# A change to a kernel

A Trainium2 kernel in Tile. Each change is traced through the code before it is run; then its result is given, and at the end why.

## The inputs

From the reference program:

~~~python
D_MODEL = 1024
BATCH = 1
SEQ = 256
DEPTH = 2
N_MIXERS = 2
N_RG_LAYERS = (DEPTH + 1) // 2
N_NSA_LAYERS = DEPTH // 2
RMS_EPS = 1e-6
D_FF = 4 * D_MODEL
D_RNN = D_MODEL
RG_BLOCKS = 4
RG_BLOCK_W = D_RNN // RG_BLOCKS
CONV_W = 4
RG_C = 8.0
N_HEADS = 16
HEAD_DIM = D_MODEL // N_HEADS
N_KV_GROUPS = 4
HEADS_PER_GROUP = N_HEADS // N_KV_GROUPS
CMP_LEN = 32
CMP_STRIDE = 16
CMP_RATIO = CMP_LEN // CMP_STRIDE
SLC_LEN = 64
N_SELECT = 16
WINDOW = 512
Q_BLOCK = 128
Q_COLS = N_HEADS * HEAD_DIM
KV_COLS = N_KV_GROUPS * HEAD_DIM
GATE_COLS = 3 * N_HEADS
NSA_IN_COLS = Q_COLS + 6 * KV_COLS + GATE_COLS
ALIBI_MAX = 8.0
NEG_INF = -1e30
FORCE_BONUS = 1e4
CHUNK = 64
N_A = DEPTH // 2
N_B = DEPTH - N_A
ALPHA = (2.0 * DEPTH) ** 0.25
BETA = (8.0 * DEPTH) ** -0.25
A_HEAD_DIM = 64
A_HEADS = D_MODEL // A_HEAD_DIM
LORA_W = 64
LORA_A = 64
LORA_G = 128
GN_EPS = 64e-5
B_HEAD_DIM = 64
B_HEADS = D_MODEL // (2 * B_HEAD_DIM)
SUBLN_EPS = 1e-5
REL_BUCKETS = 32
REL_MAX_DIST = 128
def setup_inputs(seed=0):
    out = dict(first_inputs(seed))
    for name, value in second_inputs(seed + 1).items():
        if name != "x":
            out[name + "_2"] = value
    return out
def setup_inputs(seed=0):
    import zlib
    import numpy as np
    out = dict(_drawn_inputs(seed))
    spreads = {}
    factors = {'norm_mix': 4.052,
     'norm_final': 2.861,
     'rg_b_a': 8.0,
     'rg_b_x': 8.0,
     'nsa_b_gate': 51.377,
     'nsa_pe_k': 60.474,
     'nsa_pe_v': 39.862,
     'a_w1_2': 5.345,
     'a_w2_2': 5.247,
     'a_a0_2': 6.697,
     'a_lnx_g_2': 16.612,
     'a_lnx_b_2': 44.118,
     'b_lam_2': 3.976,
     'b_subln_g_2': 5.523,
     'norm_ffn': 3.864}
    for name, (base, spread) in spreads.items():
        noise = np.random.default_rng([zlib.crc32(name.encode()), seed]).standard_normal(out[name].shape)
        drawn = base * np.exp(spread * noise) if base else spread * noise
        out[name] = __import__('jax').numpy.asarray(drawn.astype(out[name].dtype))
    for name, factor in factors.items():
        out[name] = (out[name] * factor).astype(out[name].dtype)
    return out
~~~

## The kernel

This version passes the check below. Parts that the changes do not touch are left out, as marked.

~~~python
import math
from contextlib import ExitStack
import concourse.bass as bass
import concourse.tile as tile
from concourse import mybir
from concourse.masks import make_identity
from concourse._compat import with_exitstack
F32 = mybir.dt.float32
F32R = mybir.dt.float32r
AF = mybir.ActivationFunctionType
ALU = mybir.AluOpType
AX = mybir.AxisListType
PSUM = bass.MemoryType.PSUM
P = 128
D = 1024
NT = D // P
# ... lines 17 to 19 left out
_VECS = [
    ("norm_mix0", 8), ("norm_ffn0", 8), ("norm_mix1", 8), ("norm_ffn1", 8), ("norm_final", 8),
    ("conv_w", 32), ("conv_b", 8), ("b_a", 8), ("b_x", 8), ("lam", 8),
    ("b_gate", 1), ("mu", 48), ("w0", 8), ("a0", 8), ("k_k", 8), ("k_a", 8), ("r_k", 8),
# ... lines 24 to 33 left out
NA, SC = 8, range(8)
# ... lines 35 to 40 left out
LAMBDA_INIT = 0.8 - 0.6 * math.exp(-0.3)
DECAY = math.exp(-0.5)
# ... lines 43 to 52 left out
class Net:
    def __init__(self, ctx, tc, T):
        self.ctx, self.tc, self.nc, self.T = ctx, tc, tc.nc, T
# ... lines 56 to 81 left out
    def v(self, name, j):
        o, w = _VOFF[name]
        return self.vec[:, o + j : o + j + 1]
# ... lines 85 to 97 left out
        return self.ps.tile([P, 512], F32, tag="bank", name="bank")
    def chain(self, *ops):
        last = {}
        for op in ops:
            e = op.ins.engine
            if e in last:
                self.tc.add_manual_dep(op.ins, last[e].name,
                                       mybir.DependencyInfo(mybir.DependencyClass.NoSync, mybir.DependencyReason.DATA),
                                       reason="issue order")
# ... lines 107 to 109 left out
        bank = self.bank()
# ... lines 111 to 134 left out
    def mm3(self, out, w, cols, xh, xl, start, stop):
        mm = self.nc.tensor.matmul
        wh, wl = w[0][:, cols], w[1][:, cols]
        mm(out, lhsT=wh, rhs=xh, start=start, stop=False, skip_group_check=True)
        mm(out, lhsT=wh, rhs=xl, start=False, stop=False, skip_group_check=True)
        mm(out, lhsT=wl, rhs=xh, start=False, stop=stop, skip_group_check=True)
    def pair(self, src, xh, xl, w=None, late=False, between=None):
        bank = self.bank()
# ... lines 143 to 150 left out
    def add_pair(self, bank, w, xh, xl, ks, late=False):
        xh, xl = self.ktiles(xh), self.ktiles(xl)
        wh, wl = w
        terms = [(0, wh, xh), (1, wh, xl), (2, wl, xh)]
        order = [(k, m, t) for k in ks for m in range(2) for t in terms]
        if late:
            order.sort(key=lambda o: o[2][0] == 1)
        left = [len(order) // 2] * 2
        for i, (k, m, (_, a, x)) in enumerate(order):
# ... lines 160 to 164 left out
    def stream(self, srcs, w=None, urgent=(), shared={}, after={}):
        srcs = list(enumerate(srcs))
        w = w or self.weights(srcs.pop(0)[1])
        while w:
            nxt = None
            if srcs:
                n, src = srcs.pop(0)
                with self.tc.high_priority() if n in urgent else ExitStack():
                    nxt = self.weights(src, shared.get(n), after=after.get(n, ()),
                                       copy=self.nc.vector if n in urgent else None)
            yield w
            w = nxt
    def split(self, src, hi, lo, eng=None):
        return (self.nc.scalar.activation(hi, src, AF.Copy),
                (eng or self.nc.vector).tensor_sub(lo, src, hi.bitcast(F32)))
    def split_all(self, X):
        hi, lo = self.B(F32R), self.B(F32R)
        for b in range(4):
            s = slice(2 * b, 2 * b + 2)
            self.split(X[:, s], hi[:, s], lo[:, s])
        return hi, lo
    def gain_split(self, X, j, g, hi, lo):
        nc = self.nc
        return [nc.scalar.activation(hi[:, j], X[:, j], AF.Copy, scale=self.v(g, j)),
                nc.vector.scalar_tensor_tensor(lo[:, j], X[:, j], self.v(g, j), hi[:, j].bitcast(F32),
                                               op0=ALU.mult, op1=ALU.subtract)]
# ... lines 191 to 198 left out
        bank = self.bank()
# ... lines 200 to 202 left out
    def inverse_rms(self, bank, eps=None):
# ... lines 204 to 206 left out
        self.fence2 = (nc.scalar.activation(sd, bank[:, :S], AF.Sqrt, bias=eps if eps is not None else self.eps_rms),
                       nc.vector.reciprocal(rb[:, 0], sd))
        return rb.to_broadcast([P, 2, S]), rb
    def load(self, g=None, src=None):
# ... lines 211 to 213 left out
        if src is not None:
            w = self.raw.tile([P, 2048], F32, tag="raw", name="raw")
            wh = self.hi.tile([P, 2048], F32R, tag="hi", name="whi")
            wl = self.lo.tile([P, 2048], F32R, tag="lo", name="wlo")
# ... lines 218 to 227 left out
        for b in range(4):
# ... lines 229 to 231 left out
            self.split(w[:, c], wh[:, c], wl[:, c], nc.vector if b == 3 else nc.gpsimd)
        for b in range(4):
            self.square_acc(X, b, acc)
        return X, (hi, lo, acc), (wh, wl)
# ... lines 236 to 274 left out
    def warm(self, f, after):
        t = self.mid.tile([1, 1], F32, tag="warm", name="warm", bufs=1)
        return self.nc.scalar.activation(t, after, f, scale=0.0)
    def layer_norm(self, X, l, n, srcs=None):
        split = srcs is not None
# ... lines 280 to 298 left out
        def add(n, src, first=False, last=False):
            return mm(sums[n], lhsT=self.ones, rhs=src, start=first, stop=last, skip_group_check=True)
        def take(i, bank):
# ... lines 302 to 304 left out
            if i == 0:
                Y, spare = self.B(), self.B()
                ad, aq = spare[:, 0:2], spare[:, 2:4]
                if split:
                    w0 = self.weights(srcs[0])
                nc.vector.scalar_tensor_tensor(Y[:, s], X[:, s], ALPHA, bank, op0=ALU.mult, op1=ALU.add)
                if split:
# ... lines 312 to 318 left out
                self.chain(nc.scalar.activation(pivot, sums[0], AF.Copy, scale=4.0),
                           nc.scalar.activation(Y[:, 6:8], X[:, 6:8], AF.Copy, scale=ALPHA))
                for t in pairs[1:3]:
                    nc.vector.scalar_tensor_tensor(Y[:, t], X[:, t], ALPHA, wide(pivot), op0=ALU.mult, op1=ALU.subtract)
# ... lines 323 to 325 left out
            elif i < 3:
# ... lines 327 to 331 left out
                if i == 2:
                    nc.vector.tensor_add(ad[:, 0], ad[:, 0], ad[:, 1])
                    on_pool.append(nc.gpsimd.tensor_add(aq[:, 0], aq[:, 0], aq[:, 1]))
                    if split:
# ... lines 336 to 344 left out
            if split:
# ... lines 346 to 350 left out
        def end():
            if split:
# ... lines 353 to 355 left out
            add(0, ad[:, 0], first=True)
            for j in range(2):
                add(0, Y[:, 6 + j], last=j == 1)
            add(1, aq[:, 0], first=True)
            for j in range(2):
                add(1, sq[:, j], last=j == 1)
            if split:
# ... lines 363 to 376 left out
            if split:
# ... lines 378 to 380 left out
            do(nc.scalar.activation(sd, sd, AF.Sqrt, bias=self.eps_ln))
# ... lines 382 to 384 left out
            if split:
                on_pool.extend(self.cut_lo(w, h, nc.gpsimd) for w, h in ((w1, 1), (w2, 0), (w2, 1)))
            rb = self.mid.tile([P, S], F32, tag="rb", name="rb", bufs=2)
            if split:
                lo = self.B(F32R)
                cs = [spare[:, (4 + j) % 7] for j in range(NT)]
                def shift(j):
                    do(nc.scalar.activation(cs[j], sd, AF.Copy, scale=self.v(b, j)))
                shift(0)
                do(nc.vector.reciprocal(rb, sd))
                fix = self.M(tag="sq", bufs=2)[0:64]
                do(nc.scalar.activation(fix[0:32, 1], copy[0:32], AF.Copy, scale=-1.0))
# ... lines 397 to 399 left out
                for j in range(NT):
                    do(nc.vector.scalar_tensor_tensor(Y[:, j], Y[:, j], self.v(g, j), cs[j], op0=ALU.mult, op1=ALU.add))
# ... lines 402 to 421 left out
            do(nc.vector.reciprocal(rb, sd))
            for s in pairs:
                do(nc.vector.tensor_mul(Y[:, s], Y[:, s], wide(rb)))
                j = s.start
                nc.scalar.activation(Y[:, j], Y[:, j], AF.Identity, scale=self.v(g, j), bias=self.v(b, j))
                j += 1
                do(nc.vector.tensor_scalar(Y[:, j], Y[:, j], self.v(g, j), self.v(b, j), op0=ALU.mult, op1=ALU.add))
# ... lines 429 to 431 left out
    def mlp_core(self, xh, xl, up, down, acc=None, rb=None, first=None, take=None, more=False):
# ... lines 433 to 436 left out
        def part(c, w, uh, ul, b, by_tile=False):
            order = [(kt, 2 * b + i) for kt in range(2) for i in range(2)]
            if by_tile:
                order.sort(key=lambda t: t[1])
            for kt, m in order:
# ... lines 442 to 444 left out
        def hidden(bank, after=()):
            u = self.M(tag="t")
            uh, ul = self.M(F32R, tag="uh", bufs=2), self.M(F32R, tag="ul", bufs=2)
            ops = (nc.vector.scalar_tensor_tensor(u, bank, 0.0, rb, op0=ALU.max, op1=ALU.mult),
                   nc.scalar.activation(u, u, AF.Square), *self.split(u, uh, ul))
# ... lines 450 to 479 left out
    def lru_const(self):
# ... lines 481 to 486 left out
        nc.scalar.activation(y, y, AF.Exp, scale=-1.0)
        nc.vector.tensor_scalar_add(z, y, 2.0)
        nc.vector.reciprocal(z, z)
        nc.vector.tensor_mul(z, z, y)
        nc.vector.tensor_mul(z2, z, z)
        nc.vector.tensor_scalar(acc, z2, 1.0 / 19, 1.0 / 17, op0=ALU.mult, op1=ALU.add)
# ... lines 493 to 496 left out
        nc.vector.tensor_scalar(z, lam, -1.0, 0.0, op0=ALU.mult, op1=ALU.max)
        nc.vector.scalar_tensor_tensor(acc, acc, 2.0, z, op0=ALU.mult, op1=ALU.add)
        nc.vector.tensor_scalar_mul(cv, acc, -8.0)
        self.lru_c = cv
    def rglru(self, hi, lo, acc, w0):
        nc, T = self.nc, self.T
        sm = self.sm
# ... lines 504 to 508 left out
        def conv(q):
# ... lines 510 to 516 left out
            for j in (2 * q, 2 * q + 1):
                nc.scalar.activation(xb[:, j], cpad[:, j, 3:], AF.Identity, scale=tap(3, j), bias=self.v("conv_b", j))
            for j in (2 * q, 2 * q + 1):
                for n in range(3):
                    did.append(nc.vector.scalar_tensor_tensor(xb[:, j], cpad[:, j, n : n + S], tap(n, j), xb[:, j],
                                                              op0=ALU.mult, op1=ALU.add))
            dve.extend(did)
            self.split(xb[:, s], xbh[:, s], xbl[:, s])
        def gate(q):
            for w, b, dst in ((wa, "b_a", r), (wx, "b_x", i)):
                bank = self.bank()
                for k in range(2):
                    for m in range(2):
                        c = q * 512 + k * 256 + m * P
                        self.mm3(bank[:, m * S : (m + 1) * S], w, slice(c, c + P),
                                 xbh[:, 2 * q + k], xbl[:, 2 * q + k], k == 0 and m == 0, k == 1)
                for m in range(2):
                    j = 2 * q + m
                    act.append(nc.scalar.activation(dst[:, j], bank[:, m * S : (m + 1) * S], AF.Sigmoid,
                                                    bias=self.v(b, j)))
            for j in (2 * q, 2 * q + 1):
                act.append(nc.scalar.activation(th[:, j], r[:, j], AF.Tanh, scale=self.lru_c[:, j : j + 1]))
        def scan():
            for q in range(4):
                for j in (2 * q, 2 * q + 1):
                    act.append(nc.scalar.activation(r[:, j], r[:, j], AF.Exp, scale=self.lru_c[:, j : j + 1]))
                s = pairs[q]
                a2 = self.M(tag="t")
                nc.gpsimd.tensor_mul(a2, r[:, s], r[:, s])
                nc.gpsimd.tensor_mul(i[:, s], i[:, s], xb[:, s])
                nc.vector.scalar_tensor_tensor(th[:, s], a2, 1.0, th[:, s], op0=ALU.add, op1=ALU.mult)
            for q in range(4):
                act.append(nc.scalar.activation(th[:, pairs[q]], th[:, pairs[q]], AF.Sqrt, scale=-1.0))
        def states(q):
            s = pairs[q]
            nc.vector.tensor_mul(i[:, s], i[:, s], th[:, s])
            for j in (2 * q, 2 * q + 1):
                nc.vector.tensor_tensor_scan(th[:, j], r[:, j], i[:, j], 0.0, op0=ALU.mult, op1=ALU.add)
        def branch(q):
            bank = self.pair(None, hi, lo, next(ws))
            nc.vector.tensor_mul(yg[:, pairs[q]], bank, rb)
        hh, hl = self.B(F32R), self.B(F32R)
        def gelu(q):
            act.append(nc.scalar.activation(yg[:, pairs[q]], yg[:, pairs[q]], AF.Gelu_apprx_tanh))
        def gated(q):
            s = pairs[q]
            nc.vector.tensor_mul(th[:, s], th[:, s], yg[:, s])
            self.split(th[:, s], hh[:, s], hl[:, s])
        act, dve = [], []
        pairs = [slice(2 * q, 2 * q + 2) for q in range(4)]
        ws = self.stream([T["rg_in"][n] for n in (0, 5, 6, 7)] + [T["rg_wa"], T["rg_wx"]]
                         + [T["rg_in"][n] for n in (1, 2, 3)] + [T["rg_out"][n] for n in range(4)], w0, (7, 8),
                         {**{n: (nc.vector, nc.gpsimd) for n in range(1, 7)}, 9: (nc.gpsimd, nc.gpsimd)})
        conv(0)
        self.rel_rows()
        self.lru_const()
        self.diff_lambda()
        branch(0)
        for q in (1, 2, 3):
            conv(q)
            if q == 1:
                act.append(self.warm(AF.Sigmoid, cpad[0:1, 2, 3:4]))
        wa, wx = next(ws), next(ws)
        for q in range(4):
            gate(q)
        scan()
        self.rel_spread()
        branch(1)
        branch(2)
        for q in range(4):
            states(q)
            if q == 1:
                branch(3)
            gelu(q)
            gated(q)
        self.chain(*act, *dve)
        out = [self.bank() for _ in range(4)]
        first = [next(ws), next(ws)]
        for ks in (range(6), range(6, NT)):
            for n in range(2):
                self.add_pair(out[n], first[n], hh, hl, ks)
        for n, w in enumerate(ws):
            self.add_pair(out[2 + n], w, hh, hl, range(NT))
# ... lines 600 to 605 stand in the diff
        def norm():
            nonlocal rb, rt
            rb, _ = self.rms(acc)
            bank = self.bank()
            for tt in range(2):
                for m in range(2):
                    mm(bank[:, tt : tt + 1], lhsT=acc[:, m, tt * P : (tt + 1) * P],
                       rhs=self.ones[:, 0:1], start=tt == 0 and m == 0, stop=m == 1, skip_group_check=True)
            rt = sm.tile([P, 2], F32, name="rt")
# ... lines 615 to 621 stand in the diff
            nc.gpsimd.memset(z[:, 4], 0.0)
            nc.scalar.dma_start(z[:, 4, 0:16], T[pe])
            for A in range(2):
                src = slice(64 * A, 64 * A + 64)
                for par in range(2):
                    nc.vector.tensor_mul(z[64 * par : 64 * par + 64, A:4:2], bank[src, :, par::2],
                                         rb[src, :, par::2])
            return z
        def compress(z, w1):
            bank = self.bank()
            o = bank[0:64, 0:75]
            for i in range(16):
# ... lines 634 to 650 stand in the diff
        def compress_k(hid):
            w2 = sm.tile([64, 2, 64], F32, name="w2k")
            for a in range(2):
                nc.scalar.dma_start(w2[:, a], T["nsa_w2k"])
            bank = self.bank()
            o = bank[:, 0:64].rearrange("p (g n) -> p g n", g=4)
            mm(o, lhsT=w2.rearrange("p a j -> p (a j)"), rhs=hid, start=True, stop=True)
            nc.vector.tensor_copy(kc[:, :, 0], o)
            nc.vector.tensor_sub(kc[:, :, 1], o, kc[:, :, 0].bitcast(F32))
        def compress_v(hid):
            w2 = sm.tile([64, 64], F32, name="w2v")
            nc.scalar.dma_start(w2, T["nsa_w2v"])
            rep = sm.tile([64, 4, 4, 16], F32, name="rep")
            nc.vector.tensor_copy(rep, hid.rearrange("p g (o n) -> p g o n", o=1).to_broadcast([64, 4, 4, 16]))
            bank = self.bank()
            for s2 in range(2):
                o = bank[:, s2 * 64 : s2 * 64 + 64]
                mm(o, lhsT=rep[:, 2 * s2 : 2 * s2 + 2].rearrange("p g h n -> p (g h n)"), rhs=w2,
                   start=s2 == 0, stop=True, skip_group_check=True)
            vc = sm.tile([P, 2, 1, 64], F32, name="vc")
            nc.vector.tensor_copy(vc, bank[:, 0:128].rearrange("p (s o d) -> p s o d", s=2, o=1))
            heads = self.c("heads").rearrange("p (h o) -> p h o", o=1).to_broadcast([P, 8, 64])
            for s2 in range(2):
                nc.vector.tensor_mul(vb[:, s2].rearrange("p a (h d) -> p (a h) d", d=64),
                                     vc[:, s2].to_broadcast([P, 8, 64]), heads)
        half = [slice(0, 64), slice(64, 128)]
        Kh, Kl = (self.B(F32R).rearrange("p a s -> p (a s)").rearrange("p (g b s) -> p g b s", g=4, b=2)
                  for _ in range(2))
        def keys(br):
            bank = self.pair(None, hi, lo, next(w), late=rb is None)
            if rb is None:
                norm()
            K = sm.tile([P, 4, S], F32, tag="a", name="K", bufs=NA)
            for A in range(2):
                r, o = half[A], half[1 - A]
                nc.vector.tensor_mul(K[r, A::2], bank[r], rb[r])
                nc.scalar.activation(K[o, A::2], K[r, A::2], AF.Copy)
            nc.scalar.activation(Kh[:, :, br], K, AF.Copy)
            nc.gpsimd.tensor_sub(Kl[:, :, br], K, Kh[:, :, br].bitcast(F32))
        V = vv[:, :D].rearrange("p (b t c) -> p b t c", b=2, t=2)
        def values(br):
            bank = self.bank()
            for _ in self.tokens_steps(next(w), hi, lo, bank):
                pass
            for tt in range(2):
# ... lines 696 to 703 stand in the diff
                mm(o, lhsT=wh[:, k], rhs=hi[:, k], start=k == 0, stop=False)
                mm(o, lhsT=wh[:, k], rhs=lo[:, k], start=False, stop=False)
# ... lines 706 to 719 stand in the diff
        for A in range(2):
            nc.gpsimd.memset(low[half[1 - A], A : A + 1], 1.0)
        def queries(c):
            bank = self.pair(None, hi, lo, next(w))
            x, h = (sm.tile([P, 2, 2, S], F32, tag="a", name=n, bufs=NA) for n in ("qx", "qh"))
            h = h.bitcast(F32R)
            for A in range(2):
                r, o = half[A], half[1 - A]
                for i in range(2):
                    nc.vector.scalar_tensor_tensor(x[r, A, i], bank[r, i], -0.125 / SLOPE[4 * c + 2 * i + A], rb[r, i],
                                                   op0=ALU.mult, op1=ALU.mult)
                nc.scalar.activation(x[o, A], x[r, A], AF.Copy)
                nc.scalar.activation(h[:, A], x[:, A], AF.Copy, scale=low[:, A : A + 1])
                nc.gpsimd.tensor_sub(Q[A][:, 2 * c : 2 * c + 2], x[:, A], h[:, A].bitcast(F32))
        dist = self.c("dist")
        pct = sm.tile([P, 2, S], F32, name="pct")
        dist_c, mask_c, slopes = self.c("dist_c"), self.c("mask_c"), self.c("slopes")
        bs = []
        def compressed_scores(c):
            if c == 0:
                bs.extend([self.bank(), self.bank()])
            for m in (2 * c, 2 * c + 1):
                for tt in range(2):
                    for A in range(2):
                        o = tt * S + m * 32
                        mm(bs[A][:, o : o + 32], lhsT=Q[A][:, m, tt * P : (tt + 1) * P], rhs=kc[:, m // 2],
                           start=m == 0 and tt == 0, stop=True, skip_group_check=True)
        def compressed():
            sc = sm.tile([P, 2, HQ, 16], F32, name="sc_c")
            st = sm.tile([P, 2, HQ], F32, name="st_c")
            up = lambda t: t.rearrange("p t (h o) -> p t h o", o=1).to_broadcast([P, 2, HQ, 16])
            over = lambda t, h: t.rearrange("p (t o n) -> p t o n", t=2, o=1).to_broadcast([P, 2, h, 16])
            for A in range(2):
                v = bs[A].rearrange("p (t h i n) -> p i t h n", t=2, i=2, n=16)
                nc.vector.tensor_sub(sc[:, :, A::2], over(dist_c, 8), v[:, 0])
                nc.vector.tensor_sub(sc[:, :, A::2], sc[:, :, A::2], v[:, 1])
            nc.vector.tensor_reduce(st, sc, op=ALU.max, axis=AX.X)
            nc.vector.tensor_sub(sc, sc, up(st))
            nc.gpsimd.tensor_mul(sc, sc, up(slopes.rearrange("p (t h) -> p t h", t=2)))
            nc.scalar.activation(sc, sc, AF.Exp)
            nc.gpsimd.tensor_mul(sc, sc, over(mask_c, HQ))
            nc.vector.tensor_reduce(st, sc, op=ALU.add, axis=AX.X)
            nc.vector.tensor_scalar_max(st, st, 1e-30)
            nc.vector.reciprocal(st, st)
            nc.vector.tensor_mul(st, st, gate[:, :, :, 0])
            nc.vector.tensor_mul(sc, sc, up(st))
            return sc
        def compressed_flip(sc):
            bank = self.bank()
            for s2 in range(2):
                for tt in range(2):
                    nc.tensor.transpose(bank[:, s2 * S + tt * P : s2 * S + (tt + 1) * P],
                                        sc[:, tt, 8 * s2 : 8 * s2 + 8].rearrange("p h n -> p (h n)"), self.ident)
            nc.vector.tensor_copy(pct.rearrange("p a s -> p (a s)"), bank)
        def scores(m):
            g = m // 2
            bs = [self.bank(), self.bank(), self.bank()]
            for A in range(2):
                for k in (Kh, Kl):
                    mm(bs[A], lhsT=Q[A][:, m, P:], rhs=k[:, g], start=k is Kh, stop=k is Kl)
            for A in range(2):
                for k in (Kh, Kl):
                    mm(bs[2][:, A * S : A * S + S], lhsT=Q[A][:, m, 0:P], rhs=k[:, g, :, 0:P],
                       start=A == 0 and k is Kh, stop=k is Kl, skip_group_check=True)
            return bs
        def softmax(m, bs):
            st = sm.tile([P, 2, 2, 2, 2], F32, tag="st", name="st", bufs=4)
            ps = []
            for A in range(2):
                h = 2 * m + A
                pp = sm.tile([P, 3 * S], F32, tag="a", name="pp", bufs=NA)
                p1 = pp[:, 0 : 2 * S].rearrange("p (b k) -> p b k", b=2)
                p0 = pp[:, 2 * S :].rearrange("p (b k) -> p b k", b=2)
                v1 = bs[A].rearrange("p (b k) -> p b k", b=2)
                v0 = bs[2][:, A * S : A * S + S].rearrange("p (b k) -> p b k", b=2)
                for tt, v, p, b in ((1, v1, p1, dist), (0, v0, p0, dist[:, P:])):
                    for br in range(2):
                        mx, z = (st[:, i, tt, A, br : br + 1] for i in range(2))
                        nc.vector.tensor_tensor_reduce(out=p[:, br], in0=v[:, br], in1=b, scale=SLOPE[h], scalar=3e38,
                                                       op0=ALU.add, op1=ALU.min, accum_out=mx)
                        nc.scalar.activation(p[:, br], p[:, br], AF.Exp, bias=mx, scale=-1.0, accum_out=z)
# ... lines 801 to 803 left out
            nc.vector.reciprocal(w, w)
            nc.vector.tensor_mul(w, w, gate[:, :, 2 * m : 2 * m + 2, 1:3])
# ... lines 806 to 848 left out
        def end(m):
# ... lines 850 to 854 left out
            self.split(O.rearrange("p (a s) -> p a s", a=2), oh[:, m - 1 : m + 1], ol[:, m - 1 : m + 1])
# ... lines 856 to 858 left out
        gf = gates()
        zk = paired("nsa_pek")
        gate_rows(gf)
# ... lines 862 to 912 left out
    def small_weights(self, name, r, c, eng=None):
# ... lines 914 to 916 left out
        self.split(w, h, l, eng)
        return h, l
    def lora_in(self, w, cols, x, o, first=True):
        mm = self.nc.tensor.matmul
        wh, wl = (t[:, :D].rearrange("p (k j) -> p k j", k=NT)[:, :, cols] for t in w)
        for k in range(NT):
            mm(o, lhsT=wh[:, k], rhs=x[0][k], start=first and k == 0, stop=False, skip_group_check=True)
            mm(o, lhsT=wh[:, k], rhs=x[1][k], start=False, stop=False, skip_group_check=True)
            mm(o, lhsT=wl[:, k], rhs=x[0][k], start=False, stop=k == NT - 1, skip_group_check=True)
    def lora_out(self, w, src):
        mm = self.nc.tensor.matmul
        wh, wl = w
        sh, sl = src
        for b in range(4):
            bank = self.bank()
            for m in range(2):
                c = slice((2 * b + m) * P, (2 * b + m + 1) * P)
                o = bank[:, m * S : (m + 1) * S]
                mm(o, lhsT=wh[:, c], rhs=sh, start=m == 0, stop=False, skip_group_check=True)
                mm(o, lhsT=wh[:, c], rhs=sl, start=False, stop=False, skip_group_check=True)
                mm(o, lhsT=wl[:, c], rhs=sh, start=False, stop=True, skip_group_check=True)
            yield 2 * b, bank.rearrange("p (m s) -> p m s", m=2)
    def rwkv_core(self, X, zh, zl, acc, take):
        nc, T, tc = self.nc, self.T, self.tc
        mm = nc.tensor.matmul
        sm = self.sm
# ... lines 943 to 963 left out
        for n in range(2):
            self.split(mixed[:, n], l1[0][:, n], l1[1][:, n])
# ... lines 966 to 969 left out
        for n in ("mu", "k_a"):
            o, w = _VOFF[n]
            one_minus[n] = sm.tile([P, w], F32, name="om_" + n)
            nc.vector.tensor_scalar(one_minus[n], self.vec[:, o : o + w], -1.0, 1.0, op0=ALU.mult, op1=ALU.add)
# ... lines 974 to 988 left out
        order = [*self.fence2, nc.scalar.activation(warm, cen[0:1, 0:1], AF.Sigmoid)]
        for k in range(NT):
            lora_step(k)
        def operand(m, eng=None):
            h = pm.tile([P, 2, S], F32R, tag="mh", name="mh", bufs=5)
            l = pm.tile([P, 2, S], F32R, tag="ml", name="ml", bufs=5)
            self.split(m, h, l, eng)
            return h, l
        def mix_pair(i, b, pool=False, did=[]):
            m = pm.tile([P, 2, S], F32, tag="mix", name="mix", bufs=2)
            for j in range(2):
                t = 2 * b + j
                rest = one_minus["mu"][:, 8 * i + t : 8 * i + t + 1]
                did.append(nc.gpsimd.tensor_scalar_mul(m[:, j], X[:, t], rest) if pool else
                           nc.scalar.activation(m[:, j], X[:, t], AF.Copy, scale=rest))
                did.append(nc.vector.scalar_tensor_tensor(m[:, j, 1:], X[:, t, : S - 1], self.v("mu", 8 * i + t), m[:, j, 1:],
                                                          op0=ALU.mult, op1=ALU.add))
# ... lines 1006 to 1009 left out
        def hidden():
            u = self.M(tag="sq", bufs=2)
            order.append(nc.vector.tensor_mul(u, lora, rb))
            order.append(nc.vector.tensor_add(u[:, 0, 1:], u[:, 0, 1:], u[:, 1, : S - 1]))
            order.append(nc.scalar.activation(u[half[0], 0], u[half[0], 0], AF.Tanh))
            order.extend(self.split(u[:, 0], *hid))
        xk = [self.B(F32R), self.B(F32R)]
        hid = [pm.tile([P, S], F32R, name="hid" + n) for n in "hl"]
        def normalize(b):
            order.append(nc.vector.tensor_mul(X[:, pairs[b]], X[:, pairs[b]], rb))
        for b, s in enumerate(pairs):
            for n in ((0, 1), (2,), (3,), ())[b]:
                normalize(n)
            m = mix_pair(2, b, did=order)
            order.extend(self.split(m, xk[0][:, s], xk[1][:, s]))
            if b == 0:
                hidden()
                wk.append(self.weights(T["a_w_k"][1], pool2, after=order))
        self.chain(*order)
# ... lines 1029 to 1031 left out
        def keys(c, bank=None):
            bank = self.pair(None, *xk, w=wk[c]) if bank is None else bank.rearrange("p (m s) -> p m s", m=2)
            sq = sqs[c] = self.M(tag="sq", bufs=2)
            squares[:] = [nc.scalar.activation(sq[:, j], bank[:, j], AF.Square, scale=self.v("k_k", 2 * c + j))
# ... lines 1036 to 1040 left out
        def inverse(nrm):
            inv = pm.tile([P, S], F32, name="inv")[:16]
            done = (nc.scalar.activation(inv, nrm[0:16, :S], AF.Sqrt),
                    nc.vector.tensor_scalar_max(inv, inv, 1e-12),
                    nc.vector.reciprocal(inv, inv))
            self.chain(*squares, *done)
            return inv, done
        def normalized(b, inv):
# ... lines 1049 to 1055 left out
            for m in range(2):
                j = 2 * b + m
                nc.vector.scalar_tensor_tensor(t[:, m], k2[:, j], self.v("k_k", j), bank[:, m * S : (m + 1) * S],
                                               op0=ALU.mult, op1=ALU.mult)
            nc.vector.tensor_mul(Bt[:, s], Bt[:, s], t)
            nc.vector.tensor_mul(At[:, s, 1:], E[:, s, : S - 1], t[:, :, 1:])
            nc.vector.tensor_scalar_mul(At[:, s, 0::P], t[:, :, 0::P], math.exp(CENTER))
# ... lines 1063 to 1069 left out
        for j0, bank in self.lora_out([t[half[0], 0] for t in l2], [t[half[0]] for t in hid]):
            s = slice(j0, j0 + 2)
            for m in range(2):
                nc.scalar.activation(cum[:, j0 + m], bank[:, m], AF.Sigmoid, bias=self.v("w0", j0 + m))
            nc.vector.tensor_tensor_scan(flat(cum[:, s]), keep, flat(cum[:, s]), 0.0, op0=ALU.mult, op1=ALU.add)
        for j0, bank in self.lora_out([t[half[1], 0] for t in l2], [t[half[1]] for t in hid]):
            for m in range(2):
                nc.scalar.activation(a[:, j0 + m], bank[:, m], AF.Sigmoid, bias=self.v("a0", j0 + m))
# ... lines 1078 to 1087 left out
        for s in pairs:
            nc.scalar.activation(En[:, s], cum[:, s], AF.Exp, scale=DECAY, bias=cen[:, 1:2])
            nc.gpsimd.tensor_mul(Bt[:, s], a[:, s], En[:, s])
            nc.scalar.activation(E[:, s], cum[:, s], AF.Exp, scale=-DECAY, bias=cen[:, 0:1])
        nc.gpsimd.tensor_scalar_mul(end, E[:, :, P - 1 : P], math.exp(-CENTER))
# ... lines 1093 to 1137 left out
        def prefetch(c, after=()):
# ... lines 1139 to 1176 left out
        for b, s in enumerate(pairs):
            for j in range(2 * b, 2 * b + 2):
                op = nc.scalar.activation(a[:, j], a[:, j], AF.Identity, scale=self.v("k_a", j),
                                          bias=one_minus["k_a"][:, j : j + 1])
# ... lines 1181 to 1187 left out
        for c in range(4):
# ... lines 1189 to 1194 left out
            for j in range(2):
                nc.scalar.activation(r[:, j], bank[:, j], AF.Copy, scale=self.v("r_k", 2 * c + j))
            nc.gpsimd.tensor_mul(k2[:, s], k2[:, s], r)
        gw = self.small_weights("a_g1", P, D, nc.gpsimd)
        mixed, split = [], []
        xg = []
        for b in range(4):
            m = mix_pair(5, b, did=mixed)
            h, l = (pm.tile([P, 2, S], F32R, tag=tag, name=tag, bufs=5) for tag in ("mh", "ml"))
            split.extend(self.split(m, h, l, None if b else nc.gpsimd))
            xg.append((h, l))
        xg = tiles(xg)
        def gate():
# ... lines 1208 to 1210 left out
            nc.scalar.activation(tg, o, AF.Sigmoid)
            sg = [sm.tile([P, S], F32R, name="sg" + n) for n in "hl"]
            self.split(tg, *sg)
# ... lines 1214 to 1226 left out
        def apply(bank, G, src, start, stop=False):
# ... lines 1228 to 1244 left out
        def group_norm(c, i, yb, eng):
# ... lines 1246 to 1250 left out
            nc.vector.tensor_reduce(mu, heads(yb), op=ALU.add, axis=AX.X)
# ... lines 1252 to 1254 left out
            nc.vector.tensor_reduce(var, sq, op=ALU.add, axis=AX.X)
            nc.scalar.activation(var, var, AF.Sqrt, bias=eps, scale=1.0 / 64)
            nc.vector.reciprocal(var, var)
# ... lines 1258 to 1270 left out
        def solve(c, i, e):
# ... lines 1272 to 1278 left out
            nc.scalar.activation(flat(sa[i][r]), xbk[r], AF.Copy, scale=-1.0)
# ... lines 1280 to 1288 left out
        sg = gate()
        order = [*(op for s in steps[:19] for op in s), *mixed[0:8], *(op for s in steps[19:23] for op in s), *split[2:4],
                 *mixed[8:12], *(op for s in steps[23:26] for op in s), received[3], *split[4:6], *mixed[12:16], *split[6:8],
# ... lines 1292 to 1295 left out
        for e in range(2):
            nc.gpsimd.memset(te[quarter[2 * e + 1]], 0.0)
            q = quarter[2 * e]
            order.append(nc.vector.transpose(out=te[q].rearrange("p u c -> p c u"), in_=ti[q].rearrange("p i c -> p c i")))
        self.chain(*order)
# ... lines 1301 to 1420 left out
        def gated(i):
            for b in (2 * i, 2 * i + 1):
# ... lines 1423 to 1430 left out
                self.split(g, oh[:, s], ol[:, s])
# ... lines 1432 to 1447 left out
    def half_product(self, w, i, out, xh, xl):
        order = [(k, m) for k in range(4) for m in range(4)]
        if i:
            order.sort(key=lambda t: t[1])
        for k, m in order:
# ... lines 1453 to 1457 left out
    def tokens_steps(self, w, hi, lo, bank):
        mm = self.nc.tensor.matmul
        hi, lo = self.ktiles(hi), self.ktiles(lo)
        for k in range(NT):
            wh, wl = w[0][:, k * S : (k + 1) * S], w[1][:, k * S : (k + 1) * S]
            for tt in range(2):
                t = slice(tt * P, (tt + 1) * P)
                o = bank[:, tt * S : (tt + 1) * S]
                mm(o, lhsT=hi[k][:, t], rhs=wh, start=k == 0 and tt == 0, stop=False, skip_group_check=True)
                mm(o, lhsT=hi[k][:, t], rhs=wl, start=False, stop=False, skip_group_check=True)
                mm(o, lhsT=lo[k][:, t], rhs=wh, start=False, stop=k == NT - 1, skip_group_check=True)
            yield
    def tokens(self, src, hi, lo, dst, scale=None):
        nc = self.nc
        w = self.weights(src)
        bank = self.bank()
        for _ in self.tokens_steps(w, hi, lo, bank):
            pass
        for tt in range(2):
            nc.scalar.activation(dst[:, tt], bank[:, tt * S : (tt + 1) * S], AF.Copy,
                                 **({} if scale is None else {"scale": scale[:, tt : tt + 1]}))
    def rel_rows(self):
        nc, T, sm = self.nc, self.T, self.sm
# ... lines 1481 to 1484 left out
        bank = self.bank()
        nc.tensor.matmul(bank[0:8, :NREL], lhsT=rel, rhs=oh, start=True, stop=True)
        self.row = row = sm.tile([8, NREL], F32, name="row")
        nc.scalar.activation(row, bank[0:8, :NREL], AF.Copy, scale=-1.0)
# ... lines 1489 to 1495 left out
        nc, T, sm = self.nc, self.T, self.sm
# ... lines 1497 to 1503 left out
    def diff_lambda(self):
        nc, T, sm = self.nc, self.T, self.sm
# ... lines 1506 to 1510 left out
        nc.vector.tensor_reduce(sv, pr, op=ALU.add, axis=AX.X)
        nc.scalar.activation(sv, sv, AF.Exp)
# ... lines 1513 to 1515 left out
    def diff(self, hi, lo, rb, first, take):
        nc, T = self.nc, self.T
        mm = nc.tensor.matmul
        sm = self.sm
# ... lines 1520 to 1536 left out
        def softmax(h, ba):
            pp = sm.tile([P, 2, 3 * P], F32, tag="pp", name="pp", bufs=4)
            st = sm.tile([P, 2, 2, 2], F32, tag="st", name="st", bufs=4)
            bias = self.dbias[:, h]
            sl = (slice(S, S + P), bias[:, P:]), (slice(0, S), bias)
            for tt in (1, 0):
                q, bb = sl[tt]
                for a in range(2):
                    m, z, p = st[:, 0, tt, a : a + 1], st[:, 1, tt, a : a + 1], pp[:, a, q]
                    nc.vector.tensor_tensor_reduce(out=p, in0=ba[a][:, q], in1=bb, scale=1.0, scalar=3e38,
                                                   op0=ALU.add, op1=ALU.min, accum_out=m)
                    nc.scalar.activation(p, p, AF.Exp, bias=m, scale=-1.0, accum_out=z)
            w = sm.tile([P, 2, 2], F32, tag="w", name="w", bufs=4)
            nc.vector.reciprocal(w, st[:, 1])
            nc.vector.tensor_scalar_mul(w[:, :, 1], w[:, :, 1], self.lam)
            for tt in (1, 0):
                q = sl[tt][0]
                nc.vector.tensor_scalar_mul(pp[:, 1, q], pp[:, 1, q], w[:, tt, 1:2])
                nc.vector.scalar_tensor_tensor(pp[:, 0, q], pp[:, 0, q], w[:, tt, 0:1], pp[:, 1, q],
                                               op0=ALU.mult, op1=ALU.subtract)
# ... lines 1557 to 1574 left out
        def subln(hs):
            n = hs.stop - hs.start
            nc.scalar.activation(ss[:, hs], ss[:, hs], AF.Sqrt, bias=eps, scale=1.0 / P)
            nc.vector.reciprocal(ss[:, hs], ss[:, hs])
            for h in range(hs.start, hs.stop, 2):
# ... lines 1580 to 1586 left out
                nc.scalar.activation(oh[:, h : h + 2], v, AF.Copy, scale=sub)
                nc.vector.scalar_tensor_tensor(ol[:, h : h + 2], v, sub, oh[:, h : h + 2].bitcast(F32),
                                               op0=ALU.mult, op1=ALU.subtract)
# ... lines 1590 to 1592 left out
        w = self.stream(srcs, first.weights[1])
# ... lines 1594 to 1597 left out
        def query(c):
# ... lines 1599 to 1602 left out
            nc.vector.scalar_tensor_tensor(Q[:, 2 * c : 2 * c + 2], bank, -0.125, self.wide(rb), op0=ALU.mult, op1=ALU.mult)
        def value(c):
# ... lines 1605 to 1607 left out
            for tt in range(2):
                nc.scalar.activation(Vt[:, tt, c * S : (c + 1) * S], bank[:, tt * S : (tt + 1) * S], AF.Copy,
                                     scale=rt[:, tt : tt + 1])
# ... lines 1611 to 1621 left out
        bank = self.bank()
# ... lines 1623 to 1658 left out
def build(ctx, tc, T, stages=STAGES):
# ... lines 1660 to 1726 left out
def _bucket_onehot():
# ... lines 1728 to 1732 left out
    large = 8 + (np.log(nf / f(8)) / f(math.log(16.0)) * f(8)).astype(np.int32)
# ... lines 1734 to 1746 left out
def layout(inp):
# ... lines 1748 to 1765 left out
    vec["b_gate"] = np.zeros((P, 1), np.float32)
    vec["b_gate"][: 3 * HQ, 0] = a["nsa_b_gate"][0]
# ... lines 1768 to 1770 left out
    out["nsa_in"] = _cols(w[:, :2560])
    out["nsa_gate"] = w[:, 2560:].reshape(NT, P, 48).transpose(1, 0, 2).reshape(P, NT * 48)
    out["nsa_out"] = _cols(a["nsa_w_out"][0])
# ... lines 1774 to 1822 left out
~~~

## The check

Each version is built for the chip and then run in the instruction-level simulator with its race detector on. The run must end, and the outputs must be finite and agree with the reference within bounds. A version can fail by a data race, a semaphore race, a deadlock, NaN or inf, wrong values, a read of memory that it has not written, or a refusal by the build. The simulator fills memory that was never written with NaN and refuses most reads of bytes that still belong to an earlier tile. Tile gives a tile its slot at its first write; tiles of one tag take their slots in the order in which the code first writes them, while other ready work may be reordered; a deadlock over slots is found when the kernel is built.

## Change 1, to the kernel above

~~~diff
--- before.py
+++ after.py
@@ -600,6 +600,7 @@
         return out
     def nsa(self, hi, lo, acc):
         nc, T = self.nc, self.T
+        SH = {n: (nc.vector, nc.gpsimd) for n in (2, 3, 4, 5)}
         mm = nc.tensor.matmul
         sm = self.sm
         rb = rt = None
@@ -615,7 +616,7 @@
             nc.scalar.activation(rt, bank[:, 0:2], AF.Sqrt, bias=self.eps_rms)
             nc.vector.reciprocal(rt, rt)
         order = (6, 0, 8, 4, 5, 1, 2, 3, 7, 9)
-        w = self.stream([T["nsa_in"][c] for c in order] + [T["nsa_out"][q] for q in range(4)])
+        w = self.stream([T["nsa_in"][c] for c in order] + [T["nsa_out"][q] for q in range(4)], shared=SH)
         def paired(pe):
             bank = self.pair(None, hi, lo, next(w))
             z = sm.tile([P, 5, P], F32, tag="a", name="z", bufs=NA)
@@ -634,17 +635,26 @@
                 mm(o, lhsT=w1[:, i], rhs=z[:, :, i : i + 113 : 8], start=i == 0, stop=i == 15)
             b = sm.tile([64, 1], F32, tag="b1", name="b1", bufs=2)
             nc.vector.tensor_copy(b, bank[0:64, 60:61])
-            hid = sm.tile([64, 4, 16], F32, tag="hid", name="hid", bufs=2)
-            nc.gpsimd.memset(hid, 0.0)
-            nc.scalar.activation(hid[:, :, 0:15], bank[0:64, 0:60].rearrange("p (g n) -> p g n", g=4),
-                                 AF.Gelu_apprx_tanh, bias=b)
-            return hid
+            x, u = (sm.tile([64, 4, 16], F32, tag="hid", name=n, bufs=4) for n in ("hid", "gel"))
+            nc.gpsimd.memset(x, 0.0)
+            nc.vector.tensor_scalar_add(x[:, :, 0:15], bank[0:64, 0:60].rearrange("p (g n) -> p g n", g=4), b)
+            nc.vector.tensor_mul(u, x, x)
+            nc.vector.tensor_scalar(u, u, 0.044715, 1.0, op0=ALU.mult, op1=ALU.add)
+            nc.vector.tensor_mul(u, u, x)
+            nc.vector.tensor_scalar_max(u, u, -50.0)
+            nc.scalar.activation(u, u, AF.Exp, scale=-2.0 * math.sqrt(2.0 / math.pi))
+            nc.vector.tensor_scalar_add(u, u, 1.0)
+            nc.vector.reciprocal(u, u)
+            nc.vector.tensor_mul(x, x, u)
+            return x
         w1 = {}
         for n in "kv":
             w1[n] = sm.tile([P, 16, 64], F32, tag="a", name="w1", bufs=NA)
             nc.sync.dma_start(w1[n], T["nsa_w1" + n].rearrange("p (i j) -> p i j", i=16))
         wg = sm.tile([P, NT, 48], F32, tag="a", name="wg", bufs=NA)
         nc.sync.dma_start(wg, T["nsa_gate"].rearrange("p (k j) -> p k j", k=NT))
+        wh, wl = (sm.tile([P, NT, 48], F32R, tag="a", name=n, bufs=NA) for n in ("wgh", "wgl"))
+        self.split(wg, wh, wl, nc.gpsimd)
         kc = sm.tile([P, 4, 2, 16], F32R, name="kc")
         vv = self.B().rearrange("p a s -> p (a s)")
         vb = vv[:, D:].rearrange("p (s a d) -> p s a d", s=2, a=4)
@@ -696,8 +706,6 @@
                 nc.scalar.activation(V[:, br, tt], bank[:, tt * S : (tt + 1) * S], AF.Copy, scale=rt[:, tt : tt + 1])
         gate = sm.tile([P, 2, HQ, 3], F32, name="gate")
         def gates():
-            wh, wl = (sm.tile([P, NT, 48], F32R, tag="a", name=n, bufs=NA) for n in ("wgh", "wgl"))
-            self.split(wg, wh, wl, nc.gpsimd)
             bank = self.bank()
             o = bank[0:48, 0:S]
             for k in range(NT):
@@ -706,14 +714,17 @@
                 mm(o, lhsT=wl[:, k], rhs=hi[:, k], start=False, stop=k == NT - 1)
             gf = sm.tile([48, S], F32, name="gf")
             nc.vector.tensor_mul(gf, o, rb[0:48, 0])
-            nc.scalar.activation(gf, gf, AF.Sigmoid, bias=self.v("b_gate", 0)[0:48])
+            nc.vector.tensor_scalar(gf, gf, self.v("b_gate", 0)[0:48], -80.0, op0=ALU.add, op1=ALU.max)
             return gf
         def gate_rows(gf):
             bank = self.bank()
             for tt in range(2):
                 nc.tensor.transpose(bank[:, tt * 48 : tt * 48 + 48], gf[:, tt * P : (tt + 1) * P],
                                     self.ident[0:48, 0:48])
-            nc.vector.tensor_copy(gate.rearrange("p t h b -> p (t h b)"), bank[:, 0:96])
+            g = gate.rearrange("p t h b -> p (t h b)")
+            nc.scalar.activation(g, bank[:, 0:96], AF.Exp, scale=-1.0)
+            nc.vector.tensor_scalar_add(g, g, 1.0)
+            nc.vector.reciprocal(g, g)
         Q = [self.B(F32R), self.B(F32R)]
         low = sm.tile([P, 2], F32, name="low")
         nc.gpsimd.memset(low, 0.0)
~~~

### Trace

1. The hunks, in order.
- H1: `SH` maps indices 2 to 5 to `(nc.vector, nc.gpsimd)`.
- H2: the weight stream of `nsa` gets `shared=SH`.
- H3: in `compress`, the Gelu activation becomes a chain on `x` and `u`, tag "hid", `bufs` 2 to 4, [64, 4, 16] fp32; reads PSUM `bank[0:64, 0:60]` and `b`.
- H4: the tiles `wh`, `wl` (tag "a", `NA` = 8 slots) and their split move from `gates()` to just after the `wg` load.
- H5: the same lines leave `gates()`.
- H6: the Sigmoid on `gf` becomes a VectorE add-bias and max with -80.
- H7: `gate_rows` applies Exp from PSUM `bank[:, 0:96]` into `gate`, then +1 and reciprocal.

2. H1 and H2, indices. With `w` None, `srcs.pop(0)` takes index 0, and later loads call `self.weights(src, shared.get(n), ...)`. With `order = (6, 0, 8, 4, 5, 1, 2, 3, 7, 9)`, indices 2, 3, 4, 5 are chunks 8, 4, 5, 1. Index 1 and indices 6 to 13 get None as before. The value is a pair of engines, the form that `rglru` passes for n in 1 to 6. The body of `weights` is left out. The printed tiles of that kind (`raw`, `hi`, `lo`) come from SBUF pools, so GpSimd is a legal engine for them. The change moves work between engines and adds no tile in the printed lines.

3. H3, arithmetic. Gelu tanh form is 0.5·x·(1 + tanh(c·v)), with c = sqrt(2/π) = 0.7979 and v = x(1 + 0.044715x²). Since 0.5(1 + tanh(a)) = 1/(1 + exp(-2a)), the result is x/(1 + exp(-2c·v)). The chain computes u = x², then 0.044715u + 1, then times x, which is v. It then takes exp(-2c·v), adds 1, inverts, and multiplies by x. The formula matches.

4. H3, can Exp overflow? `tensor_scalar_max(u, u, -50.0)` bounds the argument at 1.5958 × 50 = 79.8, and exp(79.8) ≈ 4.5e34 is below 3.4e38. For x = -10, v = -54.7 is clamped, and the result is about -2e-34 against a true value near 0. For x = 100, v = 4.5e4, the exponent is -7e4, Exp gives 0 and the result is x. The cube overflows only near |x| = 1e13, far beyond what the factor 60 on `nsa_pe_k` produces. The clamp line closes the suspicion.

5. H3, unwritten bytes. `nc.gpsimd.memset(x, 0.0)` covers all 16 columns, and the add overwrites columns 0 to 14. `tensor_mul(u, x, x)` writes all of `u` before any read of it. For column 15, v = 0, exp = 1, the reciprocal is 0.5, and x·0.5 = 0, the same padding value as before. The PSUM columns 0:60 and `b` (column 60) are the ones the old activation read, inside the output `bank[0:64, 0:75]`.

6. H3, operands. The add has one PSUM tensor input and a [64, 1] SBUF pointer scalar, both from partition 0. The Trainium skill, page "PSUM — Partial Sum Buffer", allows VectorE one tensor input from PSUM and does not count pointer scalars. The two-input multiplies have both inputs in quadrant 0. Both readers of the bank are now VectorE, and Tile generates the read-after-write waits from tile accesses.

7. H3, slots. Each call takes two "hid" tiles. The k and v calls take 4 in total against `bufs=4`, so neither waits even if both `x` tiles stay live until `compress_k` and `compress_v`. Each tile is 256 bytes per partition, so two more slots add 512 bytes. The pool total cannot be formed from the printed lines.

8. H4 and H5, names. In `gates()`, `wh` and `wl` now resolve to the enclosing scope of `nsa`. The generator variable `n` is local to the expression. `values` calls `tokens_steps`, a separate method with its own `wh, wl`. The split reads `wg`, whose DMA is the line above, and writes both tiles whole. Lines 862 to 912 are left out, and the printed lines never rebind the names.

9. H4, can tag "a" deadlock? First writes in code order are now `w1["k"]`, `w1["v"]`, `wg`, `wgh`, `wgl`: five of eight slots at the start. `wg` is released after the split, which needs only its DMA and slots 4 and 5. Four stay held. `wgh` and `wgl` are released after the matmuls of `gates()`, which read `hi` and `lo` and write one bank. `gates()` reads `rb`, which `norm()` sets inside the first `keys` call, so at least one `K` tile is written before it. The calls on lines 856 to 858 are left out.

10. H4, count by hand. In the old order at `gates()`: two `w1`, `wg`, any `K` tiles so far, then `wgh`, `wgl`. In the new order before `gates()`: two `w1`, `wgh`, `wgl`, and the same `K` tiles. `K` is released by its Copy and subtract into `Kh`, `Kl`, and a `queries` call holds two tiles, released by their own copies and subtract. Three left-out lines fit a few such calls, each needing at most 2 of the 4 slots not pinned. At `gates()` the new version holds one tile fewer, as `wg` is already free. After `gates()`, `zk = paired("nsa_pek")` and all later tiles see the old holders, so no printed line closes a cycle.

11. H6 and H7, values. `gf` = max(logit + bias, -80) on partitions 0 to 47, with the pointer `self.v("b_gate", 0)[0:48]` starting at partition 0. The transpose moves fp32 values unchanged, so applying the sigmoid after it is equivalent. Exp with `scale=-1.0` gives at most exp(80) ≈ 5.5e34, which is finite. The reciprocal of 1 + 5.5e34 is 1.8e-35. With the bias factor 51 a logit of +100 gives exp(-100) ≈ 0 and a gate of 1.

12. H7, coverage. The transposes write columns 0:48 (tt = 0) and 48:96 (tt = 1), all 128 partitions. `g` is [128, 2·16·3 = 96], matching `bank[:, 0:96]`. ScalarE may read PSUM, and it is the only reader of that bank. Exp now stands where Sigmoid and Gelu stood, and the Trainium skill, page "ScalarE: Activation LUTs", states that a compiler pass places the table load before each activation needing one. The same page gives Exp an error near 165 ULP, about 2e-5 relative at worst, which passes into the gates at that size or less.

13. Weighing. No printed line gives a certain fault. The formulas match, both Exp inputs are clamped, and every new tile is written whole before it is read. The residual risks are slot pressure on tag "a" from the early `wgh`/`wgl`, depending on lines 856 to 858, and SBUF space. The riskiest new access is the full-tile read `tensor_mul(u, x, x)`, closed by `nc.gpsimd.memset(x, 0.0)`. The forecast is a pass.

Verdict before the run: it passes the check (chance of passing: 85 in 100).

### Result

The version passed the check.

## Why change 1 passed

A near version produced NaN or inf:

~~~text
NonfiniteError: dt.float32@gel_3704_set:[[64, 64], [1, 64]]_acted has 35 nonfinite elements, 0.8544921875%
~~~

From that version to this one:

~~~diff
--- before.py
+++ after.py
@@ -642,4 +642,5 @@
             nc.vector.tensor_scalar(u, u, 0.044715, 1.0, op0=ALU.mult, op1=ALU.add)
             nc.vector.tensor_mul(u, u, x)
+            nc.vector.tensor_scalar_max(u, u, -50.0)
             nc.scalar.activation(u, u, AF.Exp, scale=-2.0 * math.sqrt(2.0 / math.pi))
             nc.vector.tensor_scalar_add(u, u, 1.0)
@@ -714,5 +715,5 @@
             gf = sm.tile([48, S], F32, name="gf")
             nc.vector.tensor_mul(gf, o, rb[0:48, 0])
-            nc.vector.tensor_scalar_add(gf, gf, self.v("b_gate", 0)[0:48])
+            nc.vector.tensor_scalar(gf, gf, self.v("b_gate", 0)[0:48], -80.0, op0=ALU.add, op1=ALU.max)
             return gf
         def gate_rows(gf):
~~~

The weakest place is the Exp in `compress`. The rewritten Gelu is x/(1 + exp(-1.5958·u)), with u = x(1 + 0.044715x²). fp32 ends near exp(88.7), so the Exp overflows for u below about -55.6, that is for x below about -10.06.

The line `nc.vector.tensor_scalar_max(u, u, -50.0)` caps the argument at 79.8, and exp(79.8) ≈ 4.5e34 is finite. A clamped element with x = -10 gives about -2e-34 against a true value near 0, so accuracy is kept.

The near version lacked this line. Its message names `gel`, the tile `u`, with 35 non-finite elements of 64 × 64 = 4096, which is 0.854%. The instruction is likely `nc.scalar.activation(u, u, AF.Exp, ...)`, the only activation on that tile, as the suffix `_acted` suggests. The same activation stands in the passing version, protected by the clamp just before it. The message does not say whether the k or the v call failed, and it says nothing about the gate path.

The deciding rule comes from the check and the message: an inf that an activation writes into an intermediate tile fails the run. By IEEE arithmetic, inf + 1, its reciprocal 0 and x·0 would end finite. What the chip's Exp returns for such an argument is not run.

The trace in hindsight. Step 4 decided it: the clamp holds Exp at 4.5e34. Step 13 ranked the read closed by the memset as riskiest, while the near run points to the Exp on `u`.

Step 12 is false in "near 165 ULP, about 2e-5 relative at worst". The Trainium skill, page "ScalarE: Activation LUTs", measures 165 on [1,2), computes 187 over [-10,10] and budgets 400, about 4.8e-5.

Step 2 rested on the left-out body of `weights`, step 8 on left-out lines, and steps 9 and 10 on a guess at the calls before `gates()`. The pass settles, for build and simulator, the doubts over tag "a" slots and SBUF space.

To carry over. When an activation such as Gelu or Sigmoid is rewritten as Exp, add 1 and reciprocal, compute the input at which the Exp argument passes about 88.7 and, if the inputs can reach it, check that a clamp stands before the Exp. The check fails on an intermediate inf that an activation writes, even where the final value would be finite.
